# A change to a kernel

A Trainium2 kernel in Tile. Each change is traced through the code before it is run; then its result is given, and at the end why.

## The inputs

From the reference program:

~~~python
D_MODEL = 1024
BATCH = 1
SEQ = 1024
DEPTH = 1
ATTN_HEADS = 8
ATTN_KV_HEADS = 2
ATTN_HEAD_DIM = 64
ATTN_GROUP = ATTN_HEADS // ATTN_KV_HEADS
WINDOW = 128
ATTN_BLOCK = WINDOW
ATTN_Q_WIDTH = ATTN_HEADS * ATTN_HEAD_DIM
ATTN_KV_WIDTH = ATTN_KV_HEADS * ATTN_HEAD_DIM
MLSTM_HEADS = 4
MLSTM_QK_DIM = 64
MLSTM_V_DIM = 128
MLSTM_QK_WIDTH = MLSTM_HEADS * MLSTM_QK_DIM
MLSTM_V_WIDTH = MLSTM_HEADS * MLSTM_V_DIM
MLSTM_CHUNK = 128
CONV_WIDTH = 4
D_FF = -(-(8 * D_MODEL) // (3 * 256)) * 256
NORM_EPS = 1e-6
SPLIT_SIZES = (ATTN_Q_WIDTH, ATTN_KV_WIDTH, ATTN_KV_WIDTH,
               2 * MLSTM_QK_WIDTH, MLSTM_V_WIDTH,
               MLSTM_V_WIDTH, MLSTM_HEADS, MLSTM_HEADS,
               D_MODEL, D_MODEL)
IN_WIDTH = sum(SPLIT_SIZES)
kernel_name = "hybrid_swa_sink_alibi_mlstm_gated_swiglu"
_drawn_inputs = setup_inputs
def setup_inputs(seed: int = 0) -> dict:
    key = jax.random.key(seed)
    ks = jax.random.split(key, 20)
    f32 = jnp.float32
    def nrm(k, shape, scale):
        return jax.random.normal(k, shape, f32) * scale
    return {
        "x": nrm(ks[0], (BATCH, SEQ, D_MODEL), 1.0),
        "norm1_g": 1.0 + nrm(ks[1], (DEPTH, D_MODEL), 0.02),
        "w_in": nrm(ks[2], (DEPTH, D_MODEL, IN_WIDTH), D_MODEL ** -0.5),
        "conv_w": nrm(ks[3], (DEPTH, CONV_WIDTH, 2 * MLSTM_QK_WIDTH), CONV_WIDTH ** -0.5),
        "conv_b": nrm(ks[4], (DEPTH, 2 * MLSTM_QK_WIDTH), 0.01),
        "i_bias": nrm(ks[5], (DEPTH, MLSTM_HEADS), 0.1),
        "f_bias": jnp.linspace(3.0, 6.0, MLSTM_HEADS, dtype=f32)[None, :] + nrm(ks[6], (DEPTH, MLSTM_HEADS), 0.1),
        "mlstm_norm_g": 1.0 + nrm(ks[7], (DEPTH, MLSTM_V_WIDTH), 0.02),
        "attn_sinks": nrm(ks[8], (DEPTH, ATTN_HEADS), 0.5),
        "w_attn_branch": nrm(ks[9], (DEPTH, ATTN_Q_WIDTH, D_MODEL), ATTN_Q_WIDTH ** -0.5),
        "w_mlstm_branch": nrm(ks[10], (DEPTH, MLSTM_V_WIDTH, D_MODEL), MLSTM_V_WIDTH ** -0.5),
        "w_out": nrm(ks[11], (DEPTH, D_MODEL, D_MODEL), D_MODEL ** -0.5),
        "norm2_g": 1.0 + nrm(ks[12], (DEPTH, D_MODEL), 0.02),
        "w_ffn_gate": nrm(ks[13], (DEPTH, D_MODEL, D_FF), D_MODEL ** -0.5),
        "w_ffn_up": nrm(ks[14], (DEPTH, D_MODEL, D_FF), D_MODEL ** -0.5),
        "w_ffn_down": nrm(ks[15], (DEPTH, D_FF, D_MODEL), D_FF ** -0.5),
        "final_norm_g": 1.0 + nrm(ks[16], (D_MODEL,), 0.02),
    }
def setup_inputs(seed=0):
    import zlib
    import numpy as np
    out = dict(_drawn_inputs(seed))
    spreads = {}
    factors = {'norm1_g': 3.939,
     'conv_b': 30.729,
     'i_bias': 64.0,
     'mlstm_norm_g': 8.0,
     'attn_sinks': 32.361,
     'norm2_g': 4.062,
     'final_norm_g': 8.167}
    for name, (base, spread) in spreads.items():
        noise = np.random.default_rng([zlib.crc32(name.encode()), seed]).standard_normal(out[name].shape)
        drawn = base * np.exp(spread * noise) if base else spread * noise
        out[name] = __import__('jax').numpy.asarray(drawn.astype(out[name].dtype))
    for name, factor in factors.items():
        out[name] = (out[name] * factor).astype(out[name].dtype)
    return out
~~~

## The kernel

This version passes the check below. Parts that the changes do not touch are left out, as marked.

~~~python
from contextlib import ExitStack
import numpy as np
import concourse.bass as bass
import concourse.tile as tile
from concourse import mybir
from concourse._compat import with_exitstack
F32 = mybir.dt.float32
F32R = mybir.dt.float32r
AF = mybir.ActivationFunctionType
ALU = mybir.AluOpType
PSUM = bass.MemoryType.PSUM
P = 128
S = 1024
D = 1024
FF = 2816
KD = D // P
NF = FF // P
NT = S // P
HALF = 512
EPS = 1e-6
BIG = 3.0e38
# ... lines 22 to 31 stand in the diff
    wk = ctx.enter_context(tc.tile_pool(name="wk", bufs=3))
    sm = ctx.enter_context(tc.tile_pool(name="sm", bufs=2))
    dr = ctx.enter_context(tc.tile_pool(name="dr", bufs=1, space=bass.MemoryType.DRAM))
    pm = ctx.enter_context(tc.tile_pool(name="pm", bufs=3, space=PSUM))
    ph_a = ExitStack()
    pa = ph_a.enter_context(tc.tile_pool(name="pa", bufs=2, space=PSUM))
    ph_0 = ExitStack()
    p0 = ph_0.enter_context(tc.tile_pool(name="p0", bufs=6))
    def blk(name, dtype=F32, n=1024):
        return sb.tile([P, n], dtype, name=name, tag="blk", bufs=NB)
    def work(name, dtype=F32):
        return wk.tile([P, HALF], dtype, name=name, tag="wk", bufs=3)
    def mm_ps():
        return pm.tile([P, HALF], F32, name="mm", tag="mm", bufs=3)
    def sc_ps():
        return pa.tile([P, HALF], F32, name="sc", tag="sc", bufs=2)
    def tp_ps():
        return pa.tile([P, HALF], F32, name="tp", tag="tp", bufs=2)
    def po_ps():
        return pa.tile([P, HALF], F32, name="po", tag="po", bufs=1)
    lo_eng = [V]
    def split(hi, lo, src, eng=V):
        A.activation(hi, src, AF.Copy)
        eng.tensor_tensor(lo, src, hi.bitcast(F32), ALU.subtract)
    def weights(src, nk, w=P):
        return weights_split(weights_load(src, nk * w), nk, w)
    def weights_load(src, n):
        raw = wp.tile([P, n], F32, name="wraw", tag="wraw", bufs=2)
        nc.sync.dma_start(out=raw, in_=src)
        return raw
    def weights_split(raw, nk, w=P, parts_at=None):
# ... lines 63 to 65 left out
        def part(c):
            hi = wp.tile([P, per * w], F32R, name="whi", tag="whi", bufs=5)
            lo = wp.tile([P, per * w], F32R, name="wlo", tag="wlo", bufs=5)
            split(hi, lo, raw[:, c:c + per * w], lo_eng[0])
            parts.append((hi, lo))
        for c in range(0, n, per * w):
            part(c) if parts_at is None else parts_at.append(lambda c=c: part(c))
        def at(k):
            hi, lo = parts[k // per]
# ... lines 75 to 77 left out
    def product(ps, terms, between=None):
# ... lines 79 to 85 left out
    def hs(h):
        return slice(h * HALF, (h + 1) * HALF)
    def proj(wt, act, nk, h, ps=None, between=None):
        ps = mm_ps() if ps is None else ps
        product(ps, [wt(k) + act(k, h) for k in range(nk)], between)
        return ps
    def pv2(b):
        return b.rearrange("p (h t) -> p h t", h=2)
    prm = cp.tile([P, C_END], F32, name="prm")
# ... lines 95 to 99 left out
    idn = cp.tile([P, P], F32, name="idn")
# ... lines 101 to 103 left out
    Rt = cp.tile([P, S], F32, name="Rt")
    rstd1 = cp.tile([P, NT], F32, name="rstd1")
    def rstd_of(dst, ss, n, nt):
        V.tensor_scalar(dst[:, :nt], ss, 1.0 / n, EPS, ALU.mult, ALU.add)
        G.tensor_tensor(dst[:, :nt], dst[:, :nt], nhalf[:, :nt], ALU.pow)
    def rows_of(dst, rs, c0, ps):
        for t in range(4):
            T.matmul(ps[:, t * P:(t + 1) * P], rs[:, c0 + t:c0 + t + 1].to_broadcast([P, P]), idn, start=True, stop=True)
        A.activation(dst, ps, AF.Copy)
# ... lines 113 to 115 left out
    for _ in range(6):
        T.matmul(warm, ones_r, ones_r[:, 0:1].to_broadcast([P, HALF]), start=True, stop=True)
    u, wq = [], [None] * 4
    xrs = [p0.tile([P, S], F32, name="xr", tag="x", bufs=6) for k in range(4)]
    wr = [wp.tile([P, 1024], F32, name="wraw", tag="wraw", bufs=2) for i in range(2)]
# ... lines 121 to 133 left out
    todo = [[], []]
    for i in range(2):
        wq[i] = weights_split(wr[i], KD, parts_at=todo[i])
    for k in range(KD):
        xr = xrs[k]
        h_, l_ = blk("uh", F32R), blk("ul", F32R)
# ... lines 140 to 148 left out
        if k + 4 < KD:
            xr = p0.tile([P, S], F32, name="xr", tag="x", bufs=6)
# ... lines 151 to 157 left out
    for t in range(NT):
        x_ = p0.tile([P, S], F32, name="xt", tag="x", bufs=6)
# ... lines 160 to 171 left out
    for i in range(4):
        wt = wq[i] or weights(w_fm[i], KD)
# ... lines 174 to 186 left out
    wt = weights(w_fm[4], KD)
    khl = [[blk("kh", F32R), blk("kl", F32R)] for g in range(2)]
    for h in range(2):
        ps = proj(wt, u_, KD, h)
# ... lines 191 to 199 left out
    wt = weights(w_fm[5], KD)
# ... lines 201 to 203 left out
        ps = proj(wt, u_, KD, h)
        A.activation(vT[:, hs(h)], ps, AF.Copy)
    def v_tokens(h):
        pt = tp_ps()
# ... lines 208 to 224 left out
    pA = ph_a1.enter_context(tc.tile_pool(name="pA", bufs=2))
    o = [[None, None], [None, None]]
    st_a = {}
    def attn_a(n, g):
        half, pos = n // 4, (n % 4) * P
# ... lines 230 to 235 left out
        for p in range(2):
            src, d = pv2(qT[half][p])[rows, :, pos:pos + P], slice(2 * p, 2 * p + 2)
            A.activation(qs[rows, d], src, AF.Copy)
            G.tensor_tensor(qs[rest, d], src, qs[rows, d].bitcast(F32), ALU.subtract)
        for p in range(2):
# ... lines 241 to 246 left out
            for i in range(2):
                hh = 2 * p + i
# ... lines 249 to 251 left out
        nm = sm.tile([P, 4], F32, name="nm")
# ... lines 253 to 256 left out
        for hh in range(4):
            A.activation(sv[:, hh, c0:256], sv[:, hh, c0:256], AF.Exp, bias=nm[:, hh:hh + 1], scale=1.0,
                         accum_out=den[:, hh:hh + 1])
# ... lines 260 to 262 left out
        for hh in range(4):
            G.tensor_scalar(sv[:, hh, c0:256], sv[:, hh, c0:256], den[:, hh:hh + 1], 1.0, ALU.mult, ALU.mult)
        st_a[n, g] = sv
    def attn_b(n, g):
        half, pos = n // 4, (n % 4) * P
# ... lines 268 to 274 left out
        for kb in range(k0, 2):
# ... lines 276 to 278 left out
            hi = pA.tile([P, HALF], F32R, name="pth", bufs=3)
            lo = pA.tile([P, HALF], F32R, name="ptl", bufs=3)
# ... lines 281 to 283 left out
    def attn_c(n, g):
        half, pos = n // 4, (n % 4) * P
# ... lines 286 to 299 left out
    def conv_items():
        for i in range(4):
            wt = weights(w_fm[6 + i], KD)
            cr = blk("cr")
            for h in range(2):
# ... lines 305 to 312 left out
                for j in range(2, -1, -1):
                    lag = 3 - j
                    z0 = lag if h == 0 else 0
                    dst = acc if j else res
                    if j == 0 and z0:
                        V.tensor_copy(res[:, 0:z0], acc[:, 0:z0])
                    V.scalar_tensor_tensor(dst[:, z0:], cr[:, h * HALF + z0 - lag:(h + 1) * HALF - lag], cw(j),
                                           acc[:, z0:], ALU.mult, ALU.add)
                yield
    gt = cp.tile([P, 64], F32, name="gt")
    vbv = []
    def mv_items():
        for grp in range(2):
            lo_eng[0] = V if grp else G
            ws_ = [weights(w_mv[grp, i], 4, 260) for i in range(2)]
            lo_eng[0] = G
            for t in range(NT):
                if grp == 0 and t % 2 == 0:
                    vbv.append(blk("vb", F32, NX).rearrange("p (c h v) -> p c h v", c=2, h=4))
                ps = mm_ps()
                ts = slice(t * P, (t + 1) * P)
                for k in range(KD):
                    wh, wl = ws_[k // 4](k % 4)
                    T.matmul(ps[:, 0:260], u[k][0][:, ts], wh, start=(k == 0), stop=False)
                    T.matmul(ps[:, 0:260], u[k][0][:, ts], wl, start=False, stop=False)
                    T.matmul(ps[:, 0:260], u[k][1][:, ts], wh, start=False, stop=(k == KD - 1))
                vd = vbv[t // 2][:, t % 2, grp * 2:grp * 2 + 2]
                A.activation(vd[:, :, 0:128], pv2(ps[:, 0:256]), AF.Copy, scale=rstd1[:, t:t + 1])
                V.tensor_scalar(vd[:, :, 128], ps[:, 0:2], 1.0, 1.0, ALU.max, ALU.min)
                V.tensor_scalar(gt[:, grp * 32 + t * 4:grp * 32 + t * 4 + 4], ps[:, 256:260], rstd1[:, t:t + 1], None, ALU.mult)
                yield
    def silu_qk():
        for i in range(4):
            for h in range(2):
                r = pv2(qk[i // 2][h])[:, i % 2]
                A.activation(r, r, AF.Silu, bias=prm[:, C_CB + i:C_CB + i + 1])
    def run(it, n=1):
        for _ in range(n):
            next(it, None)
    def gate(dst, wt, h, sigmoid=True):
        ps = proj(wt, u_, KD, h)
# ... lines 354 to 366 stand in the diff
    lo_eng[0] = G
    attn_a(*units[0])
    run(conv)
    v_tokens(1)
    for i in range(16):
        if i + 1 < 16:
            attn_a(*units[i + 1])
        run(conv) if i < 7 else run(mvi, 2) if i < 15 else run(gai)
        attn_b(*units[i])
        if i > 0:
            attn_c(*units[i - 1])
        if i == 8:
            silu_qk()
    r32 = slice(0, 32)
    V.tensor_copy(selr, prm[0:64, C_SEL:C_SEL + 8])
    nmub = cp.tile([64, HALF], F32R, name="nmub")
    nmu = cp.tile([32, P], F32, name="nmu")
    gtok = cp.tile([P, 160], F32, name="gtok")
    def gates():
        gv = work("gv").rearrange("p (a t) -> p a t", a=4)
        pg = sc_ps()
        for a in range(2):
            T.transpose(pg[r32, a * P:(a + 1) * P], gt[:, a * 32:(a + 1) * 32], idn)
        ip, f_, na, lf = (gv[r32, a, :] for a in range(4))
        V.tensor_scalar(ip, pg[r32, 0:P], prm[r32, C_IB:C_IB + 1], None, ALU.add)
        V.tensor_scalar(f_, pg[r32, P:2 * P], prm[r32, C_FB:C_FB + 1], None, ALU.add)
        V.scalar_tensor_tensor(na, f_, -1.0, f_, ALU.mult, ALU.min)
        A.activation(na, na, AF.Exp)
        A.activation(na, na, AF.Ln, bias=1.0)
        V.scalar_tensor_tensor(lf, f_, 0.0, na, ALU.min, ALU.subtract)
        yield
        gw = pA.tile([P, NX], F32, name="gw", tag="Y", bufs=2)[:, 0:1024].rearrange("p (a t) -> p a t", a=8)
        z, wi, enm, wst, mu, b_, cz = (gw[r32, a, :] for a in range(7))
        V.tensor_tensor_scan(b_, ones[r32, :], lf, 0.0, ALU.mult, ALU.add)
        V.tensor_tensor(z, ip, b_, ALU.subtract)
# ... lines 402 to 404 left out
        T.matmul(pc[0:1, 0:32], b_[:, P - 1:P], idn[r32, r32], start=True, stop=True)
        T.matmul(pc[0:1, 32:64], cz[:, P - 1:P], idn[r32, r32], start=True, stop=True)
# ... lines 407 to 421 left out
        A.activation(wi, mu, AF.Exp, bias=mp, scale=-1.0)
        V.tensor_tensor(na, b_, mu, ALU.add)
        A.activation(enm, na, AF.Exp, scale=-1.0)
        A.activation(wst, z, AF.Exp, bias=nmu[:, P - 1:P], scale=1.0)
# ... lines 426 to 435 left out
        pt = sc_ps()
# ... lines 437 to 442 left out
    hT = [None] * 4
# ... lines 444 to 451 left out
    def ml_a(c):
        pw = mm_ps()
        T.matmul(pw, selr[:, c:c + 1].to_broadcast([64, P]), nmub, start=True, stop=True)
        x_ = pA.tile([P, NX], F32, name="wsw", tag="X", bufs=2)
# ... lines 456 to 476 left out
    def ml_b(c):
# ... lines 478 to 491 left out
        if c < NT - 1:
            Cn = pA.tile([P, 2, 129], F32, name="C", bufs=2)
            for p in range(2):
# ... lines 495 to 498 left out
                for i in range(2):
                    r = slice(i * 64, i * 64 + 64)
                    if Cc is None:
                        V.tensor_copy(Cn[r, p], pcv[r, i])
                    else:
                        V.scalar_tensor_tensor(Cn[r, p], Cc[r, p], col(c, tdec, 2 * p + i)[r], pcv[r, i], ALU.mult, ALU.add)
            C[0] = Cn
        for p in range(2):
            pn = mm_ps() if p else tp_ps()
            pnv = pv2(pn[:, 0:258])
            for i in range(2):
                T.matmul(pnv[:, i], sw[:, slot(2 * p + i)], vc[:, 2 * p + i], start=True, stop=True)
            if c == 0:
                V.tensor_copy(num[:, 2 * p:2 * p + 2], pnv)
            else:
                V.tensor_tensor(num[:, 2 * p:2 * p + 2], pnv, num[:, 2 * p:2 * p + 2], ALU.add)
        den = sm.tile([P, 4], F32, name="mden")
        V.scalar_tensor_tensor(den, num[:, :, 128], -1.0, num[:, :, 128], ALU.mult, ALU.max)
# ... lines 517 to 519 left out
        for h in range(4):
            A.activation(hn[:, h * P:(h + 1) * P], num[:, h, 0:128], AF.Square, scale=den[:, h:h + 1],
                         accum_out=ssq[:, h:h + 1])
        rstd_of(ssq, ssq, 128, 4)
        V.tensor_tensor(den, den, ssq, ALU.mult)
        for h in range(4):
            V.tensor_scalar(hn[:, h * P:(h + 1) * P], num[:, h, 0:128], den[:, h:h + 1], None, ALU.mult)
        st_m[c, 1] = hn
    def ml_c(c):
        hn = st_m.pop((c, 1))
        if c % 2 == 0:
            hT[c // 2] = blk("hT")
        ph = po_ps()
        for h in range(4):
            T.transpose(ph[:, h * P:(h + 1) * P], hn[:, h * P:(h + 1) * P], idn)
        A.activation(hT[c // 2].rearrange("p (h t) -> p h t", h=4)[:, :, (c % 2) * P:(c % 2 + 1) * P],
                     ph.rearrange("p (h t) -> p h t", h=4), AF.Copy)
    gates_ = gates()
# ... lines 538 to 547 stand in the diff
        if c + 1 < NT:
            ml_a(c + 1)
        ml_b(c)
# ... lines 551 to 709 stand in the diff
        if i == 6:
            s_(6, sums[n, 5], x11)
        elif i == 7:
            s_(7, x11, x21)
        elif i == 3:
            s_(3, x12, sums[n, 6])
        src = {1: x11, 2: x12, 4: x22}
        hi = wp.tile([P, HALF], F32R, name="whi", tag="whi", bufs=5)
        lo = wp.tile([P, HALF], F32R, name="wlo", tag="wlo", bufs=5)
        split(hi, lo, src[i] if i in src else sums[n, i])
        hl[n, i] = (hi, lo)
    def three(ps, xh, xl, zh, zl, start, stop, more):
        T.matmul(ps, xh, zh, start=start, stop=False, skip_group_check=more)
        T.matmul(ps, xh, zl, start=False, stop=False, skip_group_check=more)
# ... lines 724 to 733 stand in the diff
    def h_sums(p, h):
        x11, x21, x12, x22 = (h[k] for k in range(4))
        def s_(i, a, b, op, eng):
            t = half("hs", "hs", 3)
            eng.tensor_tensor(t, a, b, op)
            h_store(p, i, t)
            return t
        s_(7, x11, x21, ALU.subtract, G)
# ... lines 742 to 820 stand in the diff
    draw, dop, sT, dtm = {}, {}, {}, {}
    def t_at(p):
        if (p // 2) not in sT:
            sT[p // 2] = blk("sT")
        return halves(sT[p // 2])[p % 2]
    def dload(c):
        i, p = DORD[c // NP2], c % NP2
        t = blk("ld")
# ... lines 829 to 835 stand in the diff
        if i in (1, 2, 3):
            ld(*{1: (0, 0), 2: (1, 0), 3: (1, 1)}[i], z)
        elif i == 5:
            dtm[c] = ld(0, 0), ld(0, 1)
        elif i == 7:
            dtm[c] = ld(1, 1), ld(0, 1)
        elif i == 6:
            dtm[c] = (ld(1, 1),)
        else:
            dtm[c] = (ld(1, 0),)
    def dprep(c):
        i, p = DORD[c // NP2], c % NP2
        t = draw.pop(c)
        z, tm = t[:, HALF:1024], dtm.pop(c, None)
        if i == 5:
            G.tensor_tensor(t_at(p), *tm, ALU.add)
            A.activation(z, t_at(p), AF.Copy)
        elif i == 6:
            G.tensor_tensor(t_at(p), tm[0], t_at(p), ALU.add)
            A.activation(z, t_at(p), AF.Copy)
        elif i == 7:
            G.tensor_tensor(z, *tm, ALU.add)
        elif i == 4:
            G.tensor_tensor(z, tm[0], t_at(p), ALU.add)
# ... lines 860 to 875 stand in the diff
    e, xo, ss3 = {}, {}, {}
    def load_x2(t):
        xo[t] = blk("xo")
        nc.sync.dma_start(out=xo[t], in_=x2d[t])
    def add_r(t, d, src):
        V.scalar_tensor_tensor(xo[t][:, hs(d)], src, rstd2[:, t:t + 1], xo[t][:, hs(d)], ALU.mult, ALU.add)
    def square(t, d):
        if t not in ss3:
            ss3[t] = sm.tile([P, 4], F32, name="ss3", bufs=4)
        A.activation(work("junk"), xo[t][:, hs(d)], AF.Square, scale=D ** -0.5, accum_out=ss3[t][:, d:d + 1])
    def finish(t):
        ss = ss3[t]
        rs = ss[:, 3:4]
        V.tensor_scalar(rs, ss[:, 0:1], ss[:, 1:2], EPS, ALU.add, ALU.add)
        G.tensor_tensor(rs, rs, nhalf[:, 0:1], ALU.pow)
        for d in range(2):
            x_ = xo[t][:, hs(d)]
            V.scalar_tensor_tensor(x_, x_, rs, g3[:, hs(d)], ALU.mult, ALU.mult)
            nc.sync.dma_start(out=out[0, t * P:(t + 1) * P, hs(d)], in_=x_)
    def evacuated(i, t, ps):
        if t == 0 and i in (1, 5, 3):
            e[i] = quarters("e")
        if i in (1, 5, 3):
            A.activation(e[i][t], ps, AF.Copy)
        elif i == 2:
            add_r(t, 0, ps)
            square(t, 0)
        elif i == 6:
            v, c12 = e[1][t], e[3][t]
            V.tensor_tensor(v, ps, v, ALU.add)
            V.tensor_tensor(c12, c12, v, ALU.subtract)
# ... lines 907 to 910 left out
        elif i == 7:
            w, c22 = e[1][t], e[5][t]
            V.tensor_tensor(w, ps, w, ALU.add)
            V.tensor_tensor(c22, c22, w, ALU.subtract)
# ... lines 915 to 921 left out
    for q, i in enumerate(DORD):
        more = i in (2, 3)
        if i in (1, 6, 4):
            b1 = [bank(0, t) for t in range(4)]
        elif i in (5, 7):
# ... lines 927 to 934 left out
        for p in range(NP2):
            c = q * NP2 + p
            if c + LD < NC_:
                dload(c + LD)
            if c + LP < NC_:
                dprep(c + LP)
            if p < NP2 - tail:
                for t in range(4):
                    dmm(bs[t], c, t, p == 0 and not more, p == NP2 - 1, more)
        for t in range(4):
            for p in range(NP2 - tail, NP2):
                dmm(bs[t], q * NP2 + p, t, False, p == NP2 - 1, more)
            evacuated(i, t, bs[t])
def _layout(i):
    f = np.float32
    a = {k: np.asarray(v) for k, v in i.items()}
    x = a["x"][0]
    xT = np.ascontiguousarray(x.T).reshape(KD, P, S)
    par = np.zeros((P, C_END), f)
    par[:, C_G1:C_G1 + 8] = a["norm1_g"][0].reshape(8, P).T
    par[:, C_G2:C_G2 + 8] = a["norm2_g"][0].reshape(8, P).T
    par[:, C_G3:C_G3 + 8] = a["final_norm_g"].reshape(8, P).T
    par[:, C_GM:C_GM + 4] = a["mlstm_norm_g"][0].reshape(4, P).T
    par[:, C_CW:C_CW + 16] = a["conv_w"][0].reshape(4, 4, P).transpose(2, 1, 0).reshape(P, 16)
    par[:, C_CB:C_CB + 4] = a["conv_b"][0].reshape(4, P).T
    par[:, C_SINK:C_SINK + 8] = a["attn_sinks"][0][None, :]
    par[0:32, C_IB] = np.tile(a["i_bias"][0], 8)
    par[0:32, C_FB] = np.tile(a["f_bias"][0], 8)
    r = np.arange(64) % 32
    par[0:64, C_SEL:C_SEL + 8] = r[:, None] // 4 == np.arange(8)[None, :]
    par[0:64, C_HM:C_HM + 4] = r[:, None] % 4 == np.array([0, 2, 1, 3])[None, :]
    causal = np.arange(P)[:, None] <= np.arange(P)[None, :]
    cst = np.concatenate([np.eye(P, dtype=f), np.where(causal, 0.0, -1.0e30).astype(f)], axis=1)
    dist = (np.arange(P)[:, None] - np.arange(2 * P)[None, :] + P)
    valid = (dist >= 0) & (dist < P)
    slopes = np.exp2(-8.0 * np.arange(1, 9, dtype=f) / 8).astype(f)
    ab = np.stack([np.where(valid, -(sl * dist.astype(f)), -BIG).astype(f) for sl in slopes])
    import ml_dtypes
    abias = np.ascontiguousarray(ab.transpose(1, 0, 2)).reshape(P, 2048).astype(ml_dtypes.bfloat16)
    def cols(w):
        K, N = w.shape
# ... lines 976 to 994 stand in the diff
    nc = _bacc.Bacc("TRN2", target_bir_lowering=False, num_devices=1, dynamic_dma_scratch_size=1024)
    arrays, args = {}, []
    for name, arr in zip(_NAMES, _layout(inputs)):
        arr = np.ascontiguousarray(arr)
        arrays[f"in_{name}_dram"] = arr
        args.append(nc.dram_tensor(f"in_{name}_dram", arr.shape, mybir.dt.from_np(arr.dtype), kind="ExternalInput").ap())
    args.append(nc.dram_tensor("out_0_dram", (1, S, D), F32, kind="ExternalOutput").ap())
    with tile.TileContext(nc) as tc:
        hybrid_block(tc, *args)
    r = _run(nc, [arrays], core_ids=[0])
    return r.results[0]["out_0_dram"]
~~~

## The check

Each version is built for the chip and then run in the instruction-level simulator with its race detector on. The run must end, and the outputs must be finite and agree with the reference within bounds. A version can fail by a data race, a semaphore race, a deadlock, NaN or inf, wrong values, a read of memory that it has not written, or a refusal by the build. The simulator fills memory that was never written with NaN and refuses most reads of bytes that still belong to an earlier tile. Tile gives a tile its slot at its first write; tiles of one tag take their slots in the order in which the code first writes them, while other ready work may be reordered; a deadlock over slots is found when the kernel is built.

## Change 1, to the kernel above

~~~diff
--- before.py
+++ after.py
@@ -22,10 +22,10 @@
 BF16 = mybir.dt.bfloat16
 C_G1, C_G2, C_G3, C_GM, C_CW, C_CB, C_SINK, C_IB, C_FB, C_SEL, C_HM, C_END = 0, 8, 16, 24, 28, 44, 48, 56, 57, 58, 66, 70
 @with_exitstack
-def hybrid_block(ctx, tc, xT, xt, par, g3row, cst, abias, w_fm, w_mv, w_br, w_o, w_gu, w_dn, out):
+def hybrid_block(ctx, tc, xT, xt, par, g3row, cst, abias, w_fm, w_mv, w_br, w_pr, w_dn, out):
     nc = tc.nc
     V, A, G, T = nc.vector, nc.scalar, nc.gpsimd, nc.tensor
-    NB, NB2, NX = 37, 5, 1032
+    NB, NX = 37, 1032
     cp = ctx.enter_context(tc.tile_pool(name="cp", bufs=1))
     sb = ctx.enter_context(tc.tile_pool(name="sb", bufs=1))
     wp = ctx.enter_context(tc.tile_pool(name="wp", bufs=1))
@@ -354,13 +354,17 @@
         V.tensor_tensor(dst, ps, Rt[:, hs(h)], ALU.mult)
         if sigmoid:
             A.activation(dst, dst, AF.Sigmoid)
-    mg = []
+    gad = dr.tile([KD, P, S], F32, name="gad")
+    gmd = dr.tile([KD, P, S], F32, name="gmd")
+    od = dr.tile([2, 2, P, S], F32, name="od")
     def ga_items():
         for j in range(KD):
             wt = weights(w_fm[10 + j], KD)
-            mg.append(blk("mg"))
+            ga = blk("ga")
             for h in range(2):
-                gate(mg[j][:, hs(h)], wt, h, False)
+                gate(ga[:, hs(h)], wt, h, False)
+                if h:
+                    nc.sync.dma_start(out=gad[j], in_=ga)
                 yield
     conv, mvi, gai = conv_items(), mv_items(), ga_items()
     units = [(n, g) for n in range(NT) for g in range(2)]
@@ -538,10 +542,48 @@
     run(gates_)
     run(gai)
     attn_c(*units[15])
+    for h in range(2):
+        for p in range(2):
+            nc.sync.dma_start(out=od[h, p], in_=o[h][p])
     ph_a1.close()
     pA = ph_a.enter_context(tc.tile_pool(name="pA2", bufs=2))
     for _ in gates_:
         run(gai)
+    NP2 = NF // 2
+    PG, PO, PF, PN = 0, 6, 10, 10 + 2 * NP2
+    ORDER = (1, 6, 5, 7, 2, 3, 4)
+    LA = 4
+    def halves(t):
+        return t[:, 0:HALF], t[:, HALF:1024]
+    def first_two(n0, *steps):
+        return [(n, i) for i2 in steps for n in (n0, n0 + 1) for i in i2]
+    SEQ = first_two(PG, (1,), (2,), (5,), (6, 7), (3, 4)) + [(n, i) for n in range(PG + 2, PO) for i in ORDER]
+    NSG = len(SEQ)
+    for a, b in ((PO, PF), (PF, PN)):
+        SEQ += first_two(a, (1, 5), (6, 7), (2, 3, 4)) + [(n, i) for n in range(a + 2, b) for i in ORDER]
+    fz = {}
+    def z_of(n):
+        return fz["u" if n < PO else "m" if n < PF else "f"]
+    def operand(w, i, kt, R, k=1.0):
+        (z11, z12), (z21, z22) = halves(R[2 * kt]), halves(R[2 * kt + 1])
+        if i > 3:
+            dst, a, b, op = {5: (z11, z11, z12, ALU.subtract), 6: (z11, z22, z11, ALU.add),
+                             7: (z12, z12, z22, ALU.subtract), 4: (z21, z21, z11, ALU.subtract)}[i]
+            (V if kt % 2 else G).tensor_tensor(dst, a, b, op)
+        else:
+            dst = {1: z11, 2: z21, 3: z22}[i]
+        z = blk("z" + w, F32R)
+        split(z[:, 0:HALF], z[:, HALF:1024], dst)
+        fz[w][i, kt] = halves(z)
+    fz["u"] = {(i, kt): tuple(b[:, hs(h)] for b in u[2 * kt + o_])
+               for i, o_, h in ((1, 0, 0), (2, 1, 0), (3, 1, 1)) for kt in range(4)}
+    fz["m"], fz["f"] = {}, {}
+    U_ = {}
+    def u_load(kt):
+        for k in (2 * kt, 2 * kt + 1):
+            U_[k] = blk("xz")
+            nc.sync.dma_start(out=U_[k], in_=xT[k])
+            A.activation(U_[k], U_[k], AF.Copy, scale=prm[:, C_G1 + k:C_G1 + k + 1])
     ml_a(0)
     run(gai)
     for c in range(NT):
@@ -551,159 +593,48 @@
         run(gai)
         if c > 0:
             ml_c(c - 1)
+        if c in (2, 5):
+            u_load(c // 3)
+        if c in (3, 6):
+            for i in (5, 6, 7, 4):
+                operand("u", i, c // 3 - 1, U_)
     ml_c(NT - 1)
     run(gai, 16)
     ph_a.close()
     lo_eng[0] = V
-    ph_b = ExitStack()
-    pB = ph_b.enter_context(tc.tile_pool(name="pB", bufs=1))
     pb = ctx.enter_context(tc.tile_pool(name="pb", bufs=1, space=PSUM))
-    def blk2(name, dtype=F32):
-        return pB.tile([P, NX], dtype, name=name, tag="blk2", bufs=NB2)[:, 0:1024]
+    pC = ctx.enter_context(tc.tile_pool(name="pC", bufs=1))
+    def half(name, tag, bufs):
+        return pC.tile([P, HALF], F32, name=name, tag=tag, bufs=bufs)
+    def ev_(name):
+        return half(name, "ev", 7)
     n_mm = [0]
     def mm_ps():
         n_mm[0] += 1
-        if n_mm[0] % 2:
-            return pm.tile([P, HALF], F32, name="mm", tag="mm", bufs=3)
-        return pb.tile([P, HALF], F32, name="mb", tag="mb", bufs=3)
+        return bank(n_mm[0] % 2, 0)
     def st_ps():
         return pb.tile([P, HALF], F32, name="st", tag="st", bufs=2)
-    os_ = [[None, None], [None, None]]
-    for h in range(2):
-        for p in range(2):
-            hi, lo = blk("oh", F32R), blk2("ol", F32R)
-            split(hi, lo, o[h][p])
-            os_[h][p] = (pv2(hi), pv2(lo))
-    o_ = lambda k, h: tuple(b[:, k % 2] for b in os_[h][k // 2])
-    for j in range(KD):
-        wt = weights(w_br[j], 4)
-        A.activation(mg[j], mg[j], AF.Sigmoid)
-        for h in range(2):
-            ps = proj(wt, o_, 4, h)
-            V.tensor_tensor(mg[j][:, hs(h)], ps, mg[j][:, hs(h)], ALU.mult)
-    hs_ = [[None, None], [None, None]]
-    for i in range(4):
-        wt = weights(w_fm[18 + i], KD)
-        for h in range(2):
-            if i % 2 == 0:
-                hs_[h][i // 2] = (pv2(blk2("hh", F32R)), pv2(blk("hl", F32R)))
-            sg = work("sg")
-            gate(sg, wt, h)
-            for q in range(2):
-                V.scalar_tensor_tensor(sg[:, q * 256:(q + 1) * 256],
-                                       hT[h * 2 + q][:, i * 256:(i + 1) * 256], prm[:, C_GM + i:C_GM + i + 1],
-                                       sg[:, q * 256:(q + 1) * 256], ALU.mult, ALU.mult)
-            hi, lo = (b[:, i % 2] for b in hs_[h][i // 2])
-            split(hi, lo, sg)
-    h_ = lambda k, h: tuple(b[:, k % 2] for b in hs_[h][k // 2])
-    m = []
-    for j in range(KD):
-        wt = weights(w_fm[22 + j], KD)
-        wy = weights(w_br[8 + j], 4)
-        sgs = []
-        for h in range(2):
-            sg = work("sg")
-            gate(sg, wt, h)
-            sgs.append(sg)
-        for h in range(2):
-            sg = sgs[h]
-            ps = proj(wy, h_, 4, h)
-            V.tensor_tensor(sg, ps, sg, ALU.mult)
-            V.tensor_tensor(mg[j][:, hs(h)], sg, mg[j][:, hs(h)], ALU.add)
-        hi, lo = blk("mh", F32R), blk("ml", F32R)
-        split(hi, lo, mg[j])
-        m.append((hi, lo))
-    m_ = lambda k, h: (m[k][0][:, hs(h)], m[k][1][:, hs(h)])
-    x2d = dr.tile([NT, P, D], F32, name="x2d")
-    hd_ = dr.tile([7, NF // 2, P, HALF], F32, name="hd_")
-    ss2 = cp.tile([P, 2, 8], F32, name="ss2")
-    x2t = {}
-    def to_tokens(xc, j, h):
-        pt = st_ps()
-        for t in range(4):
-            T.transpose(pt[:, t * P:(t + 1) * P], xc[:, h * HALF + t * P:h * HALF + (t + 1) * P], idn)
-        d = j // 4
-        for q in range(2):
-            tp = h * 2 + q
-            if j % 4 == 0:
-                x2t[tp] = pv2(blk("x2"))
-            dst = x2t[tp][:, :, (j % 4) * P:(j % 4 + 1) * P]
-            src = pv2(pt[:, q * 256:(q + 1) * 256])
-            if q == 0:
-                A.activation(dst, src, AF.Copy)
-            else:
-                V.tensor_copy(dst, src)
-        if j % 4 == 3:
-            for t in range(h * 4, h * 4 + 4):
-                x_, junk = x2t[t // 2][:, t % 2], work("junk")
-                if j == 3 or t % 2 == 0:
-                    A.activation(junk, x_, AF.Square, accum_out=ss2[:, d, t:t + 1])
-                else:
-                    V.tensor_tensor_reduce(junk, x_, x_, 1.0, 0.0, ALU.mult, ALU.add, ss2[:, d, t:t + 1])
-                nc.sync.dma_start(out=x2d[t, :, hs(d)], in_=x_)
-    fz = {i: [None] * 4 for i in range(1, 8)}
-    F_ = []
-    def halves(t):
-        return t[:, 0:HALF], t[:, HALF:1024]
-    def f_split(i, kt, src):
-        z = blk("z", F32R)
-        split(z[:, 0:HALF], z[:, HALF:1024], src)
-        fz[i][kt] = z
-    def f_even(kt):
-        z11, z12 = halves(F_[2 * kt])
-        f_split(1, kt, z11)
-        f_t(5, kt, z11, z11, z12, ALU.subtract)
-    def f_t(i, kt, dst, a, b, op):
-        (V if kt % 2 else G).tensor_tensor(dst, a, b, op)
-        f_split(i, kt, dst)
-    def half(name, tag, bufs):
-        return pC.tile([P, HALF], F32, name=name, tag=tag, bufs=bufs)
-    ph_b.close()
-    pC = ctx.enter_context(tc.tile_pool(name="pC", bufs=1))
-    later = []
-    for j in range(KD):
-        wt = weights(w_o[j], KD)
-        xr = wp.tile([P, 1024], F32, name="xr2", tag="wraw", bufs=2)
-        nc.sync.dma_start(out=xr, in_=xT[j])
-        xc = blk("xc")
-        f = blk("f")
-        F_.append(f)
-        g = prm[:, C_G2 + j:C_G2 + j + 1]
-        for h in range(2):
-            ps = proj(wt, m_, KD, h)
-            V.tensor_tensor(xc[:, hs(h)], ps, xr[:, hs(h)], ALU.add)
-            A.activation(f[:, hs(h)], xc[:, hs(h)], AF.Copy, scale=g)
-            later.append((xc, j, h))
-            if len(later) > 1:
-                to_tokens(*later.pop(0))
-        if j % 2 == 1 and j < 6:
-            f_even(j // 2)
-        elif j == 6:
-            f_split(1, 3, F_[6][:, 0:HALF])
-    rstd2 = cp.tile([P, 8], F32, name="rstd2")
     def bank(s, i):
         if i == 3:
             return st_ps()
         if s == 0:
             return pm.tile([P, HALF], F32, name="mm", tag="mm", bufs=3)
         return pb.tile([P, HALF], F32, name="mb", tag="mb", bufs=3)
-    ORDER = (1, 6, 5, 7, 2, 3, 4)
-    NP2 = NF // 2
-    SEQ = [(n, i) for i2 in ((1, 5), (6, 7), (2, 3, 4)) for n in range(2) for i in i2]
-    SEQ += [(n, i) for n in range(2, 2 * NP2) for i in ORDER]
-    LA = 4
     raws, hl, sums = {}, {}, {}
     def load_pair(n):
-        raws[n] = [wp.tile([P, 1024], F32, name="wraw", tag="wraw", bufs=2), blk("wr2")]
+        if n in raws or n >= PN:
+            return
+        r = [wp.tile([P, 1024], F32, name="wraw", tag="wraw", bufs=2), blk("wr2")]
         for i in range(2):
-            nc.sync.dma_start(out=raws[n][i], in_=w_gu[n, i])
+            nc.sync.dma_start(out=r[i], in_=w_pr[n, i])
+        raws[n] = [x for t in r for x in halves(t)]
     def prep(g):
         n, i = SEQ[g]
-        if n and i == 6 and n + 1 < 2 * NP2:
+        if i == 6 and n + 1 not in (PG + 1, PO, PO + 1, PF, PF + 1):
             load_pair(n + 1)
-        (x11, x12), (x21, x22) = halves(raws[n][0]), halves(raws[n][1])
+        x11, x12, x21, x22 = raws[n]
         def s_(k, a, b):
-            sums[n, k] = half("s_", "ws", 5)
+            sums[n, k] = half("s_", "ws", 4)
             G.tensor_tensor(sums[n, k], a, b, ALU.add)
         if i in (5, 6) and (n, 5) not in sums:
             s_(5, x21, x22)
@@ -724,10 +655,155 @@
         T.matmul(ps, xl, zh, start=False, stop=stop, skip_group_check=more)
     def seven(ps, n, i, more=False):
         hi, lo = hl.pop((n, i))
+        z = z_of(n)
         for kt in range(4):
             c = slice(kt * P, (kt + 1) * P)
-            zh, zl = halves(fz[i][kt])
+            zh, zl = z[i, kt]
             three(ps, hi[:, c], lo[:, c], zh, zl, kt == 0 and not more, kt == 3, more)
+    bks, evs = {}, {}
+    def product7(n, i, dst, out):
+        s = n % 2
+        b, e = bks.setdefault(n, {}), evs.setdefault(n, {})
+        k = {1: 0, 2: 0, 6: 1, 7: 2, 4: 2, 5: 3, 3: 3}[i]
+        more = i in (2, 3, 4)
+        if not more:
+            b[k] = bank(s, k)
+        seven(b[k], n, i, more)
+        if i == 1:
+            e["v"] = ev_("v")
+            A.activation(e["v"], b[0], AF.Copy)
+        elif i == 6:
+            V.tensor_tensor(e["v"], b[1], e["v"], ALU.subtract)
+        elif i == 5:
+            e["d5"] = ev_("d5")
+            A.activation(e["d5"], b[3], AF.Copy)
+        elif i == 7:
+            e["w"] = ev_("w")
+            V.tensor_tensor(e["w"], b[2], e["v"], ALU.add)
+            G.tensor_tensor(e["w"], e["w"], e["d5"], ALU.subtract)
+            out(n, 3, e["w"])
+        elif i == 2:
+            out(n, 0, b[0])
+        else:
+            ij = 1 if i == 3 else 2
+            c = dst(n, ij)
+            V.tensor_tensor(c, b[k], e["v"], ALU.subtract if i == 3 else ALU.add)
+            out(n, ij, c)
+    def out_gate(n, ij, c):
+        j, h = 2 * n + ij // 2, ij % 2
+        dst = c if ij else ev_("c")
+        (V if ij in (0, 1) else G).tensor_tensor(dst, c, Rt[:, hs(h)], ALU.mult)
+        A.activation(dst, dst, AF.Sigmoid)
+        if j >= 4:
+            nc.sync.dma_start(out=gmd[j - 4, :, hs(h)], in_=dst)
+            return
+        for q in range(2):
+            t = hT[h * 2 + q][:, j * 256:(j + 1) * 256]
+            V.scalar_tensor_tensor(t, t, prm[:, C_GM + j:C_GM + j + 1], dst[:, q * 256:(q + 1) * 256], ALU.mult, ALU.mult)
+    load_pair(PG)
+    load_pair(PG + 1)
+    u_load(2)
+    for g in range(LA):
+        prep(g)
+    todo_u = [lambda i=i, kt=kt: operand("u", i, kt, U_) for i in (5, 6, 7, 4) for kt in (2, 3)]
+    todo_u[0]()
+    u_load(3)
+    os_, hs_, mg, gmv, wt_y = {}, {}, {}, {}, {}
+    def load_o(h, p):
+        os_[h, p] = blk("o")
+        nc.sync.dma_start(out=os_[h, p], in_=od[h, p])
+    def split_o(h, p):
+        hi, lo = blk("oh", F32R), blk("ol", F32R)
+        split(hi, lo, os_[h, p])
+        os_[h, p] = (pv2(hi), pv2(lo))
+    def load_g(j):
+        for d, src, nm in ((mg, gad, "mg"), (gmv, gmd, "gv")):
+            d[j] = blk(nm)
+            nc.sync.dma_start(out=d[j], in_=src[j])
+    for g in range(NSG):
+        n, i = SEQ[g]
+        if g + LA < NSG:
+            prep(g + LA)
+        if g > 0 and todo_u[g:g + 1]:
+            todo_u[g]()
+        product7(n, i, lambda n, ij: ev_("c"), out_gate)
+        if n == PO - 1:
+            if i == 7:
+                for h in range(2):
+                    for p in range(2):
+                        load_o(h, p)
+                load_g(0)
+            elif i in (2, 3):
+                split_o(i - 2, 0)
+                split_o(i - 2, 1)
+                if i == 2:
+                    wt_y[0] = weights(w_br[0], 4)
+    for h in range(2):
+        for p in range(2):
+            hi, lo = (pv2(blk("hh", F32R)), pv2(blk("hl", F32R)))
+            hs_[h, p] = hi, lo
+            for q in range(2):
+                c = slice(q * 256, (q + 1) * 256)
+                split(hi[:, :, c], lo[:, :, c], pv2(hT[h * 2 + q][:, p * HALF:(p + 1) * HALF]))
+    o_ = lambda k, h: tuple(b[:, k % 2] for b in os_[h, k // 2])
+    h_ = lambda k, h: tuple(b[:, k % 2] for b in hs_[h, k // 2])
+    for j in range(KD):
+        if j + 1 < KD:
+            load_g(j + 1)
+        wt = wt_y.get(j) or weights(w_br[j], 4)
+        wy = weights(w_br[8 + j], 4)
+        if j == KD - 1:
+            load_pair(PO)
+            load_pair(PO + 1)
+            prep(NSG)
+            prep(NSG + 1)
+        A.activation(mg[j], mg[j], AF.Sigmoid)
+        for h in range(2):
+            ps = proj(wt, o_, 4, h)
+            V.tensor_tensor(mg[j][:, hs(h)], ps, mg[j][:, hs(h)], ALU.mult)
+        for h in range(2):
+            ps = proj(wy, h_, 4, h)
+            V.tensor_tensor(gmv[j][:, hs(h)], ps, gmv[j][:, hs(h)], ALU.mult)
+            G.tensor_tensor(mg[j][:, hs(h)], gmv[j][:, hs(h)], mg[j][:, hs(h)], ALU.add)
+        if j % 2:
+            for i in (1, 5):
+                operand("m", i, j // 2, mg)
+    x2d = dr.tile([NT, P, D], F32, name="x2d")
+    hd_ = dr.tile([7, NP2, P, HALF], F32, name="hd_")
+    ss2 = cp.tile([P, NT, KD], F32, name="ss2")
+    rstd2 = cp.tile([P, 8], F32, name="rstd2")
+    F_, xres, later = {}, {}, []
+    def to_tokens(xc, j, h):
+        pt = st_ps()
+        for t in range(4):
+            T.transpose(pt[:, t * P:(t + 1) * P], xc[:, t * P:(t + 1) * P], idn)
+        x_, junk = work("x2"), work("junk")
+        for q in range(2):
+            c = slice(q * 256, (q + 1) * 256)
+            if q == 0:
+                A.activation(x_[:, c], pt[:, c], AF.Copy)
+            else:
+                V.tensor_copy(x_[:, c], pt[:, c])
+        for t in range(4):
+            c = slice(t * P, (t + 1) * P)
+            A.activation(junk[:, c], x_[:, c], AF.Square, accum_out=ss2[:, h * 4 + t, j:j + 1])
+        nc.sync.dma_start(out=x2d[h * 4:(h + 1) * 4, :, j * P:(j + 1) * P].rearrange("t p c -> p t c"),
+                          in_=x_.rearrange("p (t c) -> p t c", t=4))
+    def load_res(n, ij):
+        j, h = 2 * (n - PO) + ij // 2, ij % 2
+        xres[n, ij] = half("xr", "hs", 3)
+        nc.sync.dma_start(out=xres[n, ij], in_=xT[j, :, hs(h)])
+    def out_x(n, ij, c):
+        j, h = 2 * (n - PO) + ij // 2, ij % 2
+        xc = c if ij else ev_("xc")
+        (V if ij == 0 else G).tensor_tensor(xc, c, xres.pop((n, ij)), ALU.add)
+        if j not in F_:
+            F_[j] = blk("f")
+        A.activation(F_[j][:, hs(h)], xc, AF.Copy, scale=prm[:, C_G2 + j:C_G2 + j + 1])
+        later.append((xc, j, h))
+        if len(later) > 1:
+            to_tokens(*later.pop(0))
+    sgs = {}
     def h_store(p, i, src):
         if i:
             nc.sync.dma_start(out=hd_[i - 1, p], in_=src)
@@ -742,79 +818,18 @@
         s1 = s_(5, x21, x22, ALU.subtract, G)
         s2 = s_(6, s1, x11, ALU.subtract, G)
         s_(3, x12, s2, ALU.add, V)
-    def done(n, ij, sg, c):
-        dst = sg[ij]
+    def dst_h(n, ij):
+        return sgs[n][ij] if n % 2 == 0 else ev_("c")
+    def out_h(n, ij, c):
+        dst = sgs[n][ij]
         if n % 2 == 0:
             (G if ij == 3 else V).tensor_tensor(dst, c, Rt[:, hs(ij % 2)], ALU.mult)
             A.activation(dst, dst, AF.Silu)
         else:
             (V if ij in (0, 2) else G).tensor_tensor(dst, c, dst, ALU.mult)
-            h_store(n // 2, {0: 1, 1: None, 2: 2, 3: 4}[ij], dst)
-    sgs, bks, evs = {}, {}, {}
-    def product7(n, i):
-        s = n % 2
-        b, e = bks.setdefault(n, {}), evs.setdefault(n, {})
-        if i == 1 and s == 0:
-            sg = [x for _ in range(2) for x in halves(blk("sg"))]
-            sgs[n] = sgs[n + 1] = sg
-        sg = sgs[n]
-        k = {1: 0, 2: 0, 6: 1, 7: 2, 4: 2, 5: 3, 3: 3}[i]
-        more = i in (2, 3, 4)
-        if not more:
-            b[k] = bank(s, k)
-        seven(b[k], n, i, more)
-        def ev(name):
-            e[name] = half(name, "ev", 6)
-            return e[name]
-        if i == 1:
-            A.activation(ev("v"), b[0], AF.Copy)
-        elif i == 6:
-            V.tensor_tensor(e["v"], b[1], e["v"], ALU.subtract)
-        elif i == 5:
-            A.activation(ev("d5"), b[3], AF.Copy)
-        elif i == 7:
-            V.tensor_tensor(ev("w"), b[2], e["v"], ALU.add)
-            G.tensor_tensor(e["w"], e["w"], e["d5"], ALU.subtract)
-            if n == 0:
-                for h in range(2):
-                    rows_of(Rt[:, hs(h)], rstd2, h * 4, pm.tile([P, HALF], F32, name="mm", tag="mm", bufs=3))
-            done(n, 3, sg, e["w"])
-        elif i == 2:
-            done(n, 0, sg, b[0])
-        else:
-            ij = 1 if i == 3 else 2
-            c = sg[ij] if s == 0 else ev("c")
-            V.tensor_tensor(c, b[k], e["v"], ALU.subtract if i == 3 else ALU.add)
-            done(n, ij, sg, c)
-            if i == 4 and s == 1:
-                h_sums(n // 2, sg)
-    load_pair(0)
-    load_pair(1)
-    for g in range(LA):
-        prep(g)
-    def f_rest(kts):
-        for kt in kts:
-            z11, z12 = halves(F_[2 * kt])
-            z21, z22 = halves(F_[2 * kt + 1])
-            if kt == 3:
-                f_t(5, kt, z11, z11, z12, ALU.subtract)
-            f_t(6, kt, z11, z22, z11, ALU.add)
-        for kt in kts:
-            z12, z22 = F_[2 * kt][:, HALF:1024], F_[2 * kt + 1][:, HALF:1024]
-            f_t(7, kt, z12, z12, z22, ALU.subtract)
-    f_rest(range(4))
-    to_tokens(*later.pop(0))
-    for kt in range(4):
-        z21, z22 = halves(F_[2 * kt + 1])
-        f_split(2, kt, z21)
-        f_split(3, kt, z22)
-        f_t(4, kt, z21, z21, F_[2 * kt][:, 0:HALF], ALU.subtract)
-    V.tensor_tensor(rstd2, ss2[:, 0], ss2[:, 1], ALU.add)
-    rstd_of(rstd2, rstd2, D, NT)
-    for g, (n, i) in enumerate(SEQ):
-        if g + LA < len(SEQ):
-            prep(g + LA)
-        product7(n, i)
+            h_store((n - PF) // 2, {0: 1, 1: None, 2: 2, 3: 4}[ij], dst)
+            if ij == 2:
+                h_sums((n - PF) // 2, sgs[n])
     DORD = (1, 5, 2, 3, 6, 7, 4)
     NC_ = 7 * NP2
     LD, LP = 6, 4
@@ -829,7 +844,7 @@
         draw[c] = t
         nc.sync.dma_start(out=t[:, 0:HALF], in_=hd_[i - 1, p])
         def ld(k, j, dst=None):
-            dst = half("lz", "ev", 6) if dst is None else dst
+            dst = ev_("lz") if dst is None else dst
             nc.sync.dma_start(out=dst, in_=w_dn[2 * p + k, :, hs(j)])
             return dst
         z = t[:, HALF:1024]
@@ -860,16 +875,54 @@
         hi, lo = blk("xzh", F32R), blk("xzl", F32R)
         split(hi, lo, t)
         dop[c] = hi, lo
+    todo = [("m", i, kt, mg) for i in (6, 7, 2, 3, 4) for kt in range(4)]
+    last_x = {1: [(1, 0), (1, 1)], 6: [(1, 2), (5, 0)], 5: [(5, 1), (5, 2)], 7: [(6, 0), (6, 1)],
+              2: [(1, 3), (6, 2), (7, 0)], 3: [(5, 3), (6, 3)], 4: [(7, 1), (7, 2), (7, 3)]}
+    res_at = {1: 3, 6: 0, 5: 1, 7: 2}
+    prep(NSG + 2)
+    prep(NSG + 3)
+    for g in range(NSG, len(SEQ)):
+        n, i = SEQ[g]
+        if g + LA < len(SEQ):
+            prep(g + LA)
+        if n < PF:
+            if i in res_at:
+                load_res(n, res_at[i])
+            if n == PF - 1 and i == 6:
+                load_pair(PF)
+            if n == PF - 1 and i == 2:
+                load_pair(PF + 1)
+            product7(n, i, lambda n, ij: ev_("c"), out_x)
+            if n == PF - 1:
+                for i_, kt in last_x[i]:
+                    operand("f", i_, kt, F_)
+                if i == 4:
+                    todo = [("f", i_, kt, F_) for i_ in (2, 3, 4) for kt in range(4)]
+        else:
+            if i == 1 and n % 2 == 0:
+                sgs[n] = sgs[n + 1] = [x for _ in range(2) for x in halves(blk("sg"))]
+            if (n, i) == (PF, 7):
+                for h in range(2):
+                    rows_of(Rt[:, hs(h)], rstd2, h * 4, pm.tile([P, HALF], F32, name="mm", tag="mm", bufs=3))
+            product7(n, i, dst_h, out_h)
+            if later:
+                to_tokens(*later.pop(0))
+                V.tensor_reduce(rstd2, ss2, mybir.AxisListType.X, ALU.add)
+                rstd_of(rstd2, rstd2, D, NT)
+        if n == PN - 1 and i in (7, 2, 3):
+            for c in {7: range(LP), 2: range(2), 3: range(2, LP)}[i]:
+                (dload if i == 7 else dprep)(c)
+        for _ in range(2):
+            if todo:
+                operand(*todo.pop(0))
     def dmm(ps, c, t, start, stop, more):
         (xh, zh), (xl, zl) = (halves(x) for x in dop[c])
         ts = slice(t * P, (t + 1) * P)
         three(ps, xh[:, ts], xl[:, ts], zh, zl, start, stop, more)
     def quarters(name):
         return [x for _ in range(2) for x in halves(blk(name))]
-    for c in range(LD):
+    for c in range(LP, LD):
         dload(c)
-    for c in range(LP):
-        dprep(c)
     g3 = blk("g3")
     nc.sync.dma_start(out=g3, in_=g3row)
     b1, b2 = None, None
@@ -976,19 +1029,19 @@
         return np.ascontiguousarray(w.reshape(K // P, P, N // P, P).transpose(2, 1, 0, 3)).reshape(N // P, P, K)
     w = a["w_in"][0]
     aq = w[:, 0:512].reshape(D, 2, 4, 64).transpose(0, 2, 1, 3).reshape(D, 512)
-    w_fm = cols(np.concatenate([aq, w[:, 512:1280], w[:, 2312:3336], w[:, 1792:2304], w[:, 3336:4360]], axis=1))
+    w_fm = cols(np.concatenate([aq, w[:, 512:1280], w[:, 2312:3336]], axis=1))
     mv = w[:, 1280:1792]
     g0 = np.concatenate([mv[:, 0:256], w[:, 2304:2308]], axis=1)
     g1 = np.concatenate([mv[:, 256:512], w[:, 2308:2312]], axis=1)
     w_mv = np.stack([g.reshape(2, 4, P, 260).transpose(0, 2, 1, 3).reshape(2, P, 1040) for g in (g0, g1)])
     wa = a["w_attn_branch"][0].reshape(2, 4, 64, D).transpose(1, 0, 2, 3).reshape(512, D)
     w_br = np.concatenate([cols(wa), cols(a["w_mlstm_branch"][0])], axis=0)
-    w_o = cols(a["w_out"][0])
-    w_gu = np.stack([cols(a[k][0]).reshape(NF // 2, 2, P, 4, 2, P).transpose(0, 1, 2, 4, 3, 5).reshape(NF // 2, 2, P, D)
-                     for k in ("w_ffn_gate", "w_ffn_up")], axis=1).reshape(NF, 2, P, D)
+    pairs = lambda t: cols(t).reshape(t.shape[1] // 256, 2, P, 4, 2, P).transpose(0, 1, 2, 4, 3, 5).reshape(-1, 2, P, D)
+    gu = np.stack([pairs(a[k][0]) for k in ("w_ffn_gate", "w_ffn_up")], axis=1).reshape(-1, 2, P, D)
+    w_pr = np.concatenate([pairs(np.concatenate([w[:, 1792:2304], w[:, 3336:4360]], axis=1)), pairs(a["w_out"][0]), gu])
     w_dn = a["w_ffn_down"][0].reshape(NF, P, D)
-    return [xT, x.reshape(NT, P, D), par, np.tile(a["final_norm_g"][None, :], (P, 1)), cst, abias, w_fm, w_mv, w_br, w_o, w_gu, w_dn]
-_NAMES = ["xT", "xt", "par", "g3row", "cst", "abias", "w_fm", "w_mv", "w_br", "w_o", "w_gu", "w_dn"]
+    return [xT, x.reshape(NT, P, D), par, np.tile(a["final_norm_g"][None, :], (P, 1)), cst, abias, w_fm, w_mv, w_br, w_pr, w_dn]
+_NAMES = ["xT", "xt", "par", "g3row", "cst", "abias", "w_fm", "w_mv", "w_br", "w_pr", "w_dn"]
 def kernel(**inputs):
     import concourse.bacc as _bacc
     from concourse.bass_utils import run_bass_kernel_spmd as _run
~~~

### Trace

1. The diff in order.
 - Head: `w_pr` replaces `w_o` and `w_gu`; `NB2` goes and `NB` stays 37.
 - Gate a: products leave through `ga` to DRAM `gad`; `gmd` and `od` are new DRAM tiles.
 - Before the mLSTM loop: `o` is stored to `od`; `SEQ`, `operand`, `fz` and `u_load` are defined.
 - mLSTM loop: `u_load` at c = 2, 5; `operand("u", ...)` at c = 3, 6, four `blk` tiles each.
 - After `ph_a.close()`: pool `pB` goes; `pC` has tag `ev` 7 (was 6) and `ws` 4 (was 5).
 - Gates, w_out and FFN all run through `product7`, with `todo_u`, `load_o`, `load_g`, `out_gate`, `out_x` and `out_h`.
 - Down projection: `dload`/`dprep` start earlier.
 - Host: `w_fm` has 18 column blocks; `w_pr` holds 6 + 4 + 22 pairs.

2. Host indices. `w_fm` is 512 + 768 + 1024 columns, so blocks 0-3, 4-9 and 10-17; `w_fm[10 + j]` with j up to 7 fits. `PG, PO, PF, PN = 0, 6, 10, 10 + 2 * NP2` with NP2 = 11 gives PN = 32, equal to the pairs stacked. `pairs` keeps the old transposition, and `halves` of the two tiles yields x11, x12, x21, x22. Indices agree.

3. PSUM. `pm` holds 3 banks and `pa` 5. After `ph_a.close()`, `pb` has `mb` 3 + `st` 2 = 5, eight in all. `mm_ps` calls `bank`, which is defined before the first call. Nothing overflows.

4. Algebra. Does running product 2 before 6 damage anything? `A.activation(e["v"], b[0], AF.Copy)` precedes product 2 in program order and touches the same bank, so it is tracked; `e["v"]` is not altered by product 2. `operand` repeats the old in-place order 5, 6, 7, 4. For `"u"`, operands 1, 2, 3 are the split `u` tiles themselves, so the in-place updates of `U_` cannot spoil them.

5. `todo_u` timing. The list is 5k2, 5k3, 6k2, 6k3, 7k2, 7k3, 4k2, 4k3 (i, then kt). Entry 0 runs before the loop and entry g before product g. The first SEQ entries are 0:(0,1), 1:(1,1), 2:(0,2), 3:(1,2), 4:(0,5), 5:(1,5), 6:(0,6), 7:(0,7), 8:(1,6), 9:(1,7), 10:(0,3), 11:(0,4), 12:(1,3), 13:(1,4). Product 4 needs 5k3 (iteration 1), product 6 needs 6k3 (iteration 3), product 7 needs 7k3 (iteration 5). Every operand is written before it is read in program order; the remaining question is slots.

6. `ws` with 4 slots. First writes: s(0,5), s(1,5), s(0,6), s(0,7), then s(1,6) in the slot of s(0,5), which frees after s(0,6) and its split. s(1,7) takes that of s(1,5) and s(0,3) that of s(0,7). Four suffice.

7. `blk` in the mLSTM loop. At c = 6: `u` 16, `hT` 3, `vb` 1, zu for kt 0 plus the new kt 1 ones 8, `xz` 2, `qk` at most 4, `ga` one or two: 36 at most. Below 37.

8. `blk` at the start of the gate phase, counting tiles that still have later readers:
 - `u`: `h_, l_ = blk("uh", F32R), blk("ul", F32R)` for eight k gives 16. `fz["u"]` names all of them, and products 1, 2, 3 up to n = 5 read them.
 - `hT`: 4, read by `out_gate` for j < 4 and by the splits into `hs_`.
 - zu for i in 5, 6, 7, 4 and kt 0, 1: 8, each read until n = 5.
 That is 28.
 - `load_pair(PG)` and `load_pair(PG + 1)`: `blk("wr2")` twice, 30.
 - `u_load(2)`: two `xz`, 32. `todo_u[0]()`: 5k2, 33. `u_load(3)`: 35.
 - Iteration 1: 5k3, 36. Iteration 2: 6k2, 37.
 - Iteration 3: 6k3 is the 38th.

9. Can something free a slot before 6k3 is first written?
 - The four `xz` tiles: `U_[4]` and `U_[5]` are read through 4k2 (`4: (z21, z21, z11, ALU.subtract)`), `U_[6]` and `U_[7]` through 4k3. The zu tiles of those operands are first written after 6k3 in the same tag, so they cannot go first.
 - zu tiles of kt 0, 1 and 5k2, 5k3, 6k2: all are read again up to n = 5.
 - `wr2` of pair 0 holds x21 and x22. `src = {1: x11, 2: x12, 4: x22}` makes its last reader the split in `prep` of entry 11, (0,4).
 - `wr2` of pair 1 lasts until entry 13.

10. Can `prep` of entry 11 run early by reordering? It needs a `whi` and a `wlo` tile, 5 slots each. Entry 11 is the twelfth such tile here, so seven of entries 0-10 must already be released by their products. Products 0-5 use operands 1, 2 and 5 only, whose tiles exist by 5k3; they release six. The seventh must be (0,6), (0,7), (1,6), (1,7) or (0,3). Product (0,6) or (1,6) reads `z[6, 3]`, the very tile 6k3. Product (0,7) or (1,7) reads operand 7's kt 2, 3 tiles, later in the `blk` order than 6k3. Product (0,3) reads only `u` operands, but entry 10's `more` accumulates into `b[3]` and starts no new tile, so could it overtake?

11. That last case needs care. TensorE's order: the Trainium skill says matmuls start and complete in program order once queued, but the scheduler may place ready work earlier. Product (0,3) writes the bank of product (0,5), and its `prep` is entry 10, the eleventh tile, which six releases allow. If (0,3) were hoisted, its `whi` would be the seventh release. But bank 3 is also read by `e["d5"]` only, at product 5, so the bank does not hold it back. Entry 11's split could then run and pair 0's `wr2` would free one slot, for 6k3. However `load_pair(2)`, in `prep` of entry 8 at iteration 4, comes after 6k3 in tag order, so it would not steal it.

12. Following that escape: 6k3 takes the slot, again 37 held. The next `blk` in order is `wr2` of pair 2, then 7k2 and the rest. Pair 1's `wr2` frees only after entry 13, the fourteenth `whi` tile, needing nine releases. With 6k3 present, products (0,6) and (1,6) can run: releases 0-5, 6, 8 and 10 make nine. Entry 12 (1,3) can then be split, then entry 13, which frees pair 1's `wr2` for pair 2's. Then 7k2 needs one more: nothing is left, since `xz` tiles wait on 4k2 behind 7k2, and pair 2's `wr2` waits on its own product 4 split, many `whi` tiles later, behind products 7 and 4 that need the missing tiles. So even the most generous reordering stops at 7k2.

13. Remaining places. The `gad`, `gmd` and `od` reads follow their stores through DRAM tiles that Tile tracks. `ss2` as `[P, NT, KD]` is fully written, one column per (t, j), before the reduce. No earlier fault appears there.

14. Forecast: `blk` needs more than its 37 slots. The operand tiles for kt 2, 3 wait for a slot whose release needs products that read those same tiles. The cycle is over slots, so the build should report it before any value is computed.

Verdict before the run: it deadlocks (chance of passing: 5 in 100).

### Result

The version deadlocked.

~~~text
DeadlockException: Deadlock detected!
Tile xr_5409 (needed by I-5410, InstDMACopy from kernel.py::795) is waiting for a slot of tag 'hs' of pool 'pC' (bufs=3); all of that tag's slots are held by xr_5312, xr_5343, xr_5378.
Tile wraw_4097 (needed by I-4099, InstDMACopy from kernel.py::629) is waiting for a slot of tag 'wraw' (without tag= or offset=, a tile's tag is its name) of pool 'wp' (bufs=2); all of that tag's slots are held by wraw_3768, wraw_3940.
Tile zu_3779 (needed by I-3780, InstActivation from kernel.py::54) is waiting for a slot of tag 'blk' of pool 'sb' (bufs=37); all of that tag's slots are held by hT_2940, hT_3157, hT_3384, hT_3580, uh_118, uh_134, uh_146, uh_166, uh_172, uh_186, uh_190, uh_194, ul_119, ul_135, ul_147, ul_167, ul_173, ul_187, ul_191, ul_195, wr2_3769, xz_3636, xz_3639, xz_3662, xz_3665, zu_3165, zu_3169, zu_3173, zu_3177, zu_3493, zu_3497, zu_3501, zu_3505, zu_3659, zu_3696, zu_3721, zu_3748.
Tile whi_3994 (needed by I-3996, InstActivation from kernel.py::54) is waiting for a slot of tag 'whi' (without tag= or offset=, a tile's tag is its name) of pool 'wp' (bufs=5); all of that tag's slots are held by whi_3743, whi_3799, whi_3846, whi_3894, whi_3970.
Tile st_4059 (needed by I-4060, InstMatmult from kernel.py::653) is waiting for a slot of tag 'st' (without tag= or offset=, a tile's tag is its name) of pool 'pb' (bufs=2); all of that tag's slots are held by st_3782, st_3807.
If the tiles on a line above must be live at the same time, raise bufs= for their tag or give some of them another tag.
  line 1055, in kernel: with tile.TileContext(nc) as tc:
~~~

## Trying a fix

Step 12 found it: zu_3779 is 7k2. The 37 holders are 16 `uh`/`ul`, 4 `hT`, 8 early `zu`, 4 `xz`, `zu_3659`, `zu_3696`, `zu_3721`, `zu_3748` and `wr2_3769`, pair 2's. The `xz` tiles must leave `blk`, and kt 2 must finish before kt 3.

~~~diff
--- before.py
+++ after.py
@@ -555,5 +555,5 @@
     LA = 4
     def halves(t):
-        return t[:, 0:HALF], t[:, HALF:1024]
+        return t if isinstance(t, tuple) else (t[:, 0:HALF], t[:, HALF:1024])
     def first_two(n0, *steps):
         return [(n, i) for i2 in steps for n in (n0, n0 + 1) for i in i2]
@@ -582,7 +582,8 @@
     def u_load(kt):
         for k in (2 * kt, 2 * kt + 1):
-            U_[k] = blk("xz")
-            nc.sync.dma_start(out=U_[k], in_=xT[k])
-            A.activation(U_[k], U_[k], AF.Copy, scale=prm[:, C_G1 + k:C_G1 + k + 1])
+            U_[k] = halves(blk("xz")) if kt < 2 else (half("xz", "hs", 3), work("xz"))
+            for h in range(2):
+                nc.sync.dma_start(out=U_[k][h], in_=xT[k, :, hs(h)])
+                A.activation(U_[k][h], U_[k][h], AF.Copy, scale=prm[:, C_G1 + k:C_G1 + k + 1])
     ml_a(0)
     run(gai)
@@ -631,5 +632,7 @@
     def prep(g):
         n, i = SEQ[g]
-        if i == 6 and n + 1 not in (PG + 1, PO, PO + 1, PF, PF + 1):
+        if i == 1:
+            load_pair(n)
+        if i == 6 and n + 1 not in (PG + 1, PG + 2, PO, PO + 1, PF, PF + 1):
             load_pair(n + 1)
         x11, x12, x21, x22 = raws[n]
@@ -706,7 +709,6 @@
     for g in range(LA):
         prep(g)
-    todo_u = [lambda i=i, kt=kt: operand("u", i, kt, U_) for i in (5, 6, 7, 4) for kt in (2, 3)]
+    todo_u = [lambda i=i, kt=kt: operand("u", i, kt, U_) for kt in (2, 3) for i in (5, 6, 7, 4)]
     todo_u[0]()
-    u_load(3)
     os_, hs_, mg, gmv, wt_y = {}, {}, {}, {}, {}
     def load_o(h, p):
@@ -727,4 +729,6 @@
         if g > 0 and todo_u[g:g + 1]:
             todo_u[g]()
+        if g == 3:
+            u_load(3)
         product7(n, i, lambda n, ij: ev_("c"), out_gate)
         if n == PO - 1:
~~~

With `xz` halves in the idle `hs` and `wk` slots, 30 tiles plus seven `zu` make 37. `prep` of entry 11 frees pair 0's `wr2` before 4k3, and pair 2 loads only after entry 13 has freed pair 1's. Operands 5, 6 and 7 of kt 3 still precede products 4, 6 and 7. The w_out and FFN starts also come near 37 and lean on reordering, so a hidden second deadlock is the main risk. Chance of passing: 66 in 100.

The patched version passed the check.

The pass, in the simulator and not on a chip, confirms that the slot cycle is gone and that the feared second deadlock at the w_out and FFN starts does not occur. The patch cures the fault for the check. It gives up the early loads of pair 2 and kt 3. "Must leave `blk`" is too strong: moving enough other tiles would also serve. That kt 2 "must finish before kt 3" is too strong as well: each kt puts two halves in `hs` and two in `wk`, and each tag has 3 slots, so in this placement the halves of both cannot all be live together, but a slot frees when its own half has had its last use. The later pair 2 load was not tested alone.

## Why change 1 failed

Tile writes the tiles of one tag first in code order, so a tile that waits for a slot holds back every later tile of its tag. A slot whose last reader stands behind such a tile cannot come free. That is the stated rule of Tile. Before the change, `gate` read the `u` tiles directly through `proj`, so the gate products kept no `zu` or `xz` tiles in `blk` beside `u` and `hT`.

On a chip. The build stops while the instructions are being ordered, so no program exists and nothing reaches a chip.

The trace in hindsight. The forecast was right, and by the real cause. Steps 8, 9 and 12 decided it, and they hold: the count passes the slots at 6k3, and reordered products carry the schedule only as far as 7k2. The result settles the doubt of step 11, whether reordering could rescue the schedule: it helps, but not enough. Step 7 rests partly on left-out lines (`qk`); the message stops later and does not contradict it. The patched version bears the count out: with the late `xz` outside `blk`, kt 2 finished before kt 3, and pair 2 loaded later, 37 slots suffice.

To carry over. When a change keeps more tiles alive in one shared tag, count the holders at each new first write, in code order, and ask whether any holder's last reader stands behind a tile that still waits in that tag.
